# A change to a kernel

A Trainium2 kernel in Tile. Each change is traced through the code before it is run; then its result is given, and at the end why.

## The inputs

From the reference program:

~~~python
D_MODEL = 1024
BATCH = 1
SEQ = 512
DEPTH = 2
HEAD_DIM = 64
CONV_CH = 256
CONV_WIDTH = 3
HGRN_HEADS = 4
HGRN_DK = 64
HGRN_DV = 64
HGRN_QK = HGRN_HEADS * HGRN_DK
HGRN_WIDTH = HGRN_HEADS * HGRN_DV
CHUNK = 64
FOX_HEADS = 8
FOX_WIDTH = FOX_HEADS * HEAD_DIM
Q_BLOCK = 128
MIX_WIDTH = CONV_CH + HGRN_WIDTH + FOX_WIDTH
MIX_IN_SIZES = (CONV_CH, CONV_CH, CONV_CH,
                HGRN_QK, HGRN_QK, HGRN_WIDTH, HGRN_WIDTH,
                FOX_WIDTH, FOX_WIDTH, FOX_WIDTH, FOX_HEADS)
MIX_IN = sum(MIX_IN_SIZES)
D_FF = 2816
EPS = 1e-6
MASK_VALUE = -1e30
kernel_name = "hybrid_parallel_conv_hgrn2_fox_macaron"
_drawn_inputs = setup_inputs
def setup_inputs(seed: int = 0) -> dict:
    key = jax.random.key(seed)
    ks = jax.random.split(key, 17)
    nrm = jax.random.normal
    f32 = jnp.float32
    return {
        "x": nrm(ks[0], (BATCH, SEQ, D_MODEL), f32),
        "ffn1_norm": 1.0 + 0.02 * nrm(ks[1], (DEPTH, D_MODEL), f32),
        "ffn1_w_in": nrm(ks[2], (DEPTH, D_MODEL, 2 * D_FF), f32) * D_MODEL ** -0.5,
        "ffn1_w_out": nrm(ks[3], (DEPTH, D_FF, D_MODEL), f32) * D_FF ** -0.5,
        "mix_norm": 1.0 + 0.02 * nrm(ks[4], (DEPTH, D_MODEL), f32),
        "w_mix_in": nrm(ks[5], (DEPTH, D_MODEL, MIX_IN), f32) * D_MODEL ** -0.5,
        "conv_w": nrm(ks[6], (DEPTH, CONV_WIDTH, CONV_CH), f32) * CONV_WIDTH ** -0.5,
        "hgrn_lb_logits": nrm(ks[7], (DEPTH, HGRN_QK), f32),
        "hgrn_out_gain": 1.0 + 0.02 * nrm(ks[8], (DEPTH, HGRN_DV), f32),
        "fox_q_gain": 1.0 + 0.02 * nrm(ks[9], (DEPTH, HEAD_DIM), f32),
        "fox_k_gain": 1.0 + 0.02 * nrm(ks[10], (DEPTH, HEAD_DIM), f32),
        "fox_f_bias": 2.0 + 0.5 * nrm(ks[11], (DEPTH, FOX_HEADS), f32),
        "w_mix_out": nrm(ks[12], (DEPTH, MIX_WIDTH, D_MODEL), f32) * MIX_WIDTH ** -0.5,
        "ffn2_norm": 1.0 + 0.02 * nrm(ks[13], (DEPTH, D_MODEL), f32),
        "ffn2_w_in": nrm(ks[14], (DEPTH, D_MODEL, 2 * D_FF), f32) * D_MODEL ** -0.5,
        "ffn2_w_out": nrm(ks[15], (DEPTH, D_FF, D_MODEL), f32) * D_FF ** -0.5,
    }
def setup_inputs(seed=0):
    import zlib
    import numpy as np
    out = dict(_drawn_inputs(seed))
    spreads = {}
    factors = {'ffn1_norm': 3.086,
     'hgrn_out_gain': 6.995,
     'fox_q_gain': 8.0,
     'fox_k_gain': 8.0,
     'ffn2_norm': 5.439}
    for name, (base, spread) in spreads.items():
        noise = np.random.default_rng([zlib.crc32(name.encode()), seed]).standard_normal(out[name].shape)
        drawn = base * np.exp(spread * noise) if base else spread * noise
        out[name] = __import__('jax').numpy.asarray(drawn.astype(out[name].dtype))
    for name, factor in factors.items():
        out[name] = (out[name] * factor).astype(out[name].dtype)
    return out
~~~

## The kernel

This version passes the check below. Parts that the changes do not touch are left out, as marked.

~~~python
from contextlib import ExitStack
import concourse.bass as bass
import concourse.tile as tile
from concourse import mybir
from concourse._compat import with_exitstack
from concourse.masks import make_identity
F32 = mybir.dt.float32
F32R = mybir.dt.float32r
BF16 = mybir.dt.bfloat16
U8 = mybir.dt.uint8
I32 = mybir.dt.int32
AF = mybir.ActivationFunctionType
# ... lines 13 to 15 left out
SILU = "silu_and_others"
NOSYNC = mybir.DependencyInfo(mybir.DependencyClass.NoSync, mybir.DependencyReason.DATA)
BANKS = {"mm": 3, "sc": 2, "pt": 2, "po": 1}
LOOK, LAG = 3, 1
P = 128
T = 512
D = 1024
DEPTH = 2
KD = D // P
FF = 2816
NFF = FF // P
CHUNKS = ((0, 8), (8, 8), (16, 6))
# ... lines 28 to 33 stand in the diff
CH = 64
NCH = T // CH
HD = 64
NH = 8
C_X, C_B, C_C, H_Q, H_F, H_I, H_G = (256 * i for i in range(7))
F_Q, F_K, F_V, F_F = 1792, 2304, 2816, 3328
NEGATIVE = ("P1", "P7", "P4")
SUM = {
    "P2": (1, 0), "P1": (0, 0), "P5": (0, 0), "P6": (0, 0), "P7": (0, 1), "P3": (1, 1), "P4": (0, 0),
}
def plan(covered):
    into = lambda c: [
        ("I", f, p) for f in range(max(covered, c[0]), c[0] + c[1], 2) for p in ORDER_IN
    ]
    outof = lambda c: [("O", (c, g), p) for p in ORDER_OUT for g in range(2)]
    seq = into(CHUNKS[0])
    for c, pattern in ((0, "IIIIO" + "IIO" * 11 + "IOIO"), (1, "IIIIO" + "IOIIO" * 5 + "IOIOO")):
        ii, oo = iter(into(CHUNKS[c + 1])), iter(outof(c))
        seq += [next(ii if k == "I" else oo) for k in pattern]
        assert next(ii, None) is None and next(oo, None) is None
    at = {s: n for n, s in enumerate(seq)}
    N = len(seq)
    todo, lives, loose = {n: [] for n in range(-1, N)}, [], []
    def when(n, rank, *what):
        todo[max(n, -1)].append((rank, what))
    def between(a, b, *what):
        loose.append((max(a, 0), max(b, 0), what))
# ... lines 61 to 67 left out
    for u in dict.fromkeys((k, w) for k, w, _ in seq):
        kind, w = u
        split = {p: at[kind, w, p] - LEAD for p in ORDER_IN}
        begin = {0: split["P1"] - AHEAD_LOAD, 1: split["P2"] - AHEAD_LOAD, 3: split["P4"] - AHEAD_LOAD}
# ... lines 72 to 103 left out
    for c in range(2):
        n0 = {p: at["O", (c, 0), p] for p in ORDER_OUT}
        last = at["I", CHUNKS[c + 1][0] + (4, 2)[c], "P4"] - 1
# ... lines 107 to 115 left out
    for a, b, what in sorted(loose, key=lambda x: (x[1], x[0])):
# ... lines 117 to 127 left out
class Trunk:
    def __init__(self, ctx, tc):
# ... lines 130 to 132 left out
        self.const = ctx.enter_context(tc.tile_pool(name="const", bufs=1))
        self.res = ctx.enter_context(tc.tile_pool(name="res", bufs=1))
        self.wp = ctx.enter_context(tc.tile_pool(name="wp", bufs=1))
        self.ps = ctx.enter_context(
            tc.tile_pool(name="ps", bufs=1, space=bass.MemoryType.PSUM)
# ... lines 138 to 140 left out
        self.ones_mean = self.const.tile([P, P], F32, tag="ones_mean", name="ones_mean")
        nc.vector.memset(self.ones_mean, 1.0 / D)
        self.epsc = self.const.tile([P, 1], F32, tag="epsc", name="epsc")
        nc.vector.memset(self.epsc, EPS)
        self.xT = self.res.tile([P, KD, T], F32, tag="xT", name="xT")
        self.xh, self.xl = [None] * KD, [None] * KD
        self.uid = 0
        self.ntog = 0
        self.tab, self.tab_users = None, []
        self.chain = {}
    def build_consts(self, scratch):
# ... lines 152 to 172 left out
        pt = scratch(I32)[:, :P]
        nc.gpsimd.iota(ft, pattern=[[1, P]], base=0, channel_multiplier=0)
        nc.gpsimd.iota(pt, pattern=[[0, P]], base=0, channel_multiplier=1)
# ... lines 176 to 180 left out
        nc.vector.tensor_tensor(x, ft, pt, op=ALU.bitwise_xor)
# ... lines 182 to 192 left out
        nc.vector.tensor_scalar(self.maskb, later, scalar1=-1e30, scalar2=None, op0=ALU.mult)
        nc.vector.tensor_tensor(self.utri[:, :P], ftf, ptf, op=ALU.is_ge)
        of = scratch(F32)[:, P:]
        nc.vector.memset(of, 1.0)
        nc.vector.tensor_copy(self.utri[:, P:], of)
    def n(self, s):
        self.uid += 1
        return f"{s}_{self.uid}"
    def bank(self, tag):
        return self.ps.tile([P, T], F32, tag=tag, name=self.n(tag), bufs=BANKS[tag])
    def next4(self):
        self.ntog += 1
        return [self.bank(t) for t in (("mm", "mm", "mm", "po"), ("sc", "sc", "pt", "pt"))[self.ntog % 2]]
    def table(self, name):
        p = self.nc.scalar.preload_act_table_set(name)
        for user in self.tab_users:
            self.tc.add_manual_dep(p.ins, user, NOSYNC, reason="table order")
        self.tab_users = []
        self.tab = p.ins.name
    def act(self, out, in_, func, **kw):
        i = self.nc.scalar.activation(out, in_, func, **kw)
        if self.tab is not None:
            self.tc.add_manual_dep(i.ins, self.tab, NOSYNC, reason="table order")
        self.tab_users.append(i.ins.name)
        return i
    def follow(self, engine, i):
# ... lines 219 to 225 stand in the diff
        s3 = st[:, : kk * c].rearrange("p (k c) -> p k c", k=kk)
        at = 0
        for ap in parts:
# ... lines 229 to 239 stand in the diff
        hh, ll = (hl[:, a + skew : a + skew + n] for a in (0, 1024))
        w = n // pieces
        for c in range(0, n, w):
# ... lines 243 to 249 stand in the diff
    def mm3(self, acc, ah, al, bh, bl, first, last, parted=False, keep=False):
        nc = self.nc
        n = bh.shape[-1]
        for c in (slice(0, n // 2), slice(n // 2, n)) if parted else (slice(0, n),):
            i = nc.tensor.matmul(
                acc[:, c], ah, bh[:, c], start=first and c.start == 0, stop=False,
                skip_group_check=True,
            )
            if keep:
                self.follow("p", i)
        nc.tensor.matmul(acc, ah, bl, start=False, stop=False, skip_group_check=True)
        i = nc.tensor.matmul(acc, al, bh, start=False, stop=last, skip_group_check=True)
        if keep:
            self.follow("p", i)
# ... lines 264 to 270 stand in the diff
            if callable(mid) and k == nk - 2:
# ... lines 272 to 279 stand in the diff
                if end
                else [(job, j) for j in range(kk) for job in jobs]
            )
# ... lines 283 to 295 stand in the diff
            yield
    def xact(self, k):
        return self.xh[k], self.xl[k]
    def begin_norm(self, gain_ap):
        nc = self.nc
        self.gain = self.const.tile([P, KD], F32, tag="gain", name=self.n("gain"), bufs=2)
        nc.sync.dma_start(self.gain, gain_ap.rearrange("(k p) -> p k", p=P))
        self.sqacc = None
    def norm_part(self, j, pool, xj=None, part=None):
        nc = self.nc
        if xj is None:
            xj = self.xT[:, j, :]
        if part != 1:
            x2 = self.res.tile([P, 2, T], F32R, tag=f"x{j}", name=self.n("x2"))
            self.xh[j], self.xl[j] = x2[:, 0, :], x2[:, 1, :]
            a = nc.scalar.activation(self.xh[j], xj, AF.Copy, scale=self.gain[:, j : j + 1])
            b = nc.vector.scalar_tensor_tensor(
                out=self.xl[j], in0=xj, scalar=self.gain[:, j : j + 1], in1=self.xh[j],
                op0=ALU.mult, op1=ALU.subtract,
            )
        if part == 0:
            self.follow("a", a)
            self.follow("v", b)
            return
        if j == 0:
            self.sqacc = self.res.tile([P, T], F32, tag="sqa", name=self.n("sqa"))
            nc.scalar.activation(self.sqacc, xj, AF.Square)
# ... lines 323 to 358 stand in the diff
            last = out is not None
            self.ntog += 1
            if last:
                xs = self.turn_x()
            for dg in range(2):
                banks = self.next4()
                def parts(k, kk, dg=dg):
                    r = slice((f0 + k) * P, (f0 + k + kk) * P)
                    return [w_out[r, dg * 512 : (dg + 1) * 512]]
                spans = [slice(c, c + P) for c in (0, 128, 256, 384)]
                self.stream(
                    [
                        (bk, slice(0, T), c) if last else (bk, c, None)
                        for bk, c in zip(banks, spans)
                    ],
                    parts, lambda k: (self.hh[k // 2][:, k % 2, :], self.hl[k // 2][:, k % 2, :]), nf,
                )
                if last:
                    for i in range(4):
                        o = self.xo[dg * 4 + i]
                        nc.vector.scalar_tensor_tensor(
                            out=o, in0=banks[i], scalar=0.5, in1=xs[dg * 4 + i],
                            op0=ALU.mult, op1=ALU.add,
                        )
                        nc.sync.dma_start(out[0, spans[i], dg * T : (dg + 1) * T], o)
                    continue
                for i in range(4):
                    j = dg * 4 + i
                    xj = self.xT[:, j, :]
                    nc.vector.scalar_tensor_tensor(
                        out=xj, in0=banks[i], scalar=0.5, in1=xj,
                        op0=ALU.mult, op1=ALU.add,
# ... lines 391 to 446 stand in the diff
                [P, 4, T // 2], F32, tag=f"r{('0123', '4512')[c][2 * a + b]}", name=self.n("hq")
            )
        return self.hq[c, a, b]
    def hidden(self, out, g, u, other):
        if other:
            return self.nc.vector.scalar_tensor_tensor(
# ... lines 453 to 495 stand in the diff
            return (
                nc.scalar.activation(hi, src, AF.Copy, scale=-1.0),
                nc.vector.scalar_tensor_tensor(
                    out=lo, in0=src, scalar=-1.0, in1=hi, op0=ALU.mult, op1=ALU.subtract
# ... lines 500 to 506 stand in the diff
        A, V, G, S = (lambda i, e=e: self.follow(e, i) for e in "avgs")
        raw, sums, parts, mov = {}, {}, {}, {}
        def src(u, q):
            kind, w = u
            if kind == "I":
                r, c, v = (q % 2) * 512, (q // 2) * FF + w * P, w_in
            else:
                r, c, v = (CHUNKS[w[0]][0] + 4 * (q % 2)) * P, (q // 2) * 512 + w[1] * 256, w_out
            return v[r : r + 512, c : c + 2 * P].rearrange("(k p) c -> p k c", p=P)
        def load(u, q, tag):
            raw[u, q] = t = self.res.tile([P, 4, 2 * P], F32, tag=f"x{tag}", name=self.n("w"))
            S(nc.sync.dma_start(t, src(u, q)))
        def add(u, q, q2):
            G(nc.gpsimd.dma_start(raw[u, q], src(u, q2), accum_op=ALU.add))
        def total(u, name):
            q = lambda i: raw[u, i]
            if name == "S2" and u[0] == "I":
                sums[u] = fp.tile([P, 4, 2 * P], F32, tag="S", name=self.n("S"), bufs=2)
            t, a, b, op = {
                "S1": lambda: (q(2), q(2), q(3), ALU.add),
                "S2": lambda: (sums.get(u, q(2)), q(2), q(0), ALU.add),
                "S3": lambda: (q(0), sums[u], q(3), ALU.subtract),
                "S4": lambda: (q(1), q(1), sums[u], ALU.add),
            }[name]()
            V(nc.vector.tensor_tensor(t, a, b, op=op))
        def prepare(kind, w, p):
            u = kind, w
            t = {
                "P1": lambda: raw[u, 0], "P2": lambda: raw[u, 1], "P5": lambda: raw[u, 2],
                "P6": lambda: sums[u] if kind == "I" else raw[u, 2], "P7": lambda: raw[u, 0],
                "P3": lambda: raw[u, 1] if kind == "I" else raw[u, 2], "P4": lambda: raw[u, 3],
            }[p]()
            src = t.rearrange("p k c -> p (k c)")
            hl = self.wp.tile([P, 2 * 1024 + 64], F32R, tag="hl", name=self.n("hl"), bufs=3)
            hi, lo = (hl[:, a + SKEW_HELD : a + SKEW_HELD + 1024] for a in (0, 1024))
            A(nc.scalar.copy(hi, src))
            parts[u, p] = [a.rearrange("p (k c) -> p k c", k=4) for a in (hi, lo)]
            return lambda: V(nc.vector.tensor_sub(lo, src, hi))
        def moving(c, p):
            hi, lo = (
                fp.tile([P, 4, H], F32R, tag=f"m{w}", name=self.n("m"), bufs=2) for w in "hl"
# ... lines 548 to 554 left out
        def add_second(u):
            G(nc.gpsimd.dma_start(raw[u, 1], sums[u], accum_op=ALU.add))
        do = {
            "load": load, "add": add, "adds": add_second, "total": total, "moving": moving,
            "hidden": total_hidden,
        }
        def product(u, p, bank, start, stop, parted):
            hi, lo = parts.pop((u, p))
            xh, xl = self.xc[p] if u[0] == "I" else mov[u[1][0], p]
            for i in range(2):
                acc, c = bank[:, i * H : (i + 1) * H], slice(i * P, (i + 1) * P)
                for k in range(4):
                    self.mm3(
                        acc, hi[:, k, c], lo[:, k, c], xh[:, k, :], xl[:, k, :],
                        start and i == 0 and k == 0, stop and i == 1 and k == 3,
                        parted and i == 0 and k == 0, True,
                    )
        tmp = lambda tag: fp.tile([P, T], F32, tag=tag, name=self.n(tag), bufs=2)
        pair = lambda t: t.rearrange("p (i t) -> p i t", i=2)
        tags = {0: (0, 3), 1: (5, 1), 2: (4, 2)}
        self.hh, self.hl = [], []
        names = (("mm", "mm", "mm", "po"), ("sc", "sc", "pt", "pt"))
        def run(n):
            for name, args in steps[n]:
                do[name](*args)
        u = seq[0][:2]
        for q in (2, 0, 3, 1):
            raw[u, q] = t = fp.tile(
                [P, 4, 2 * P], F32, tag=("mh", "ml")[q % 2], name=self.n("w"), bufs=2
# ... lines 584 to 602 stand in the diff
            k = {"P2": "c", "P5": "b", "P3": "b"}.get(p, "a")
            if p in new:
                work[u, k] = bank(kind)
            acc = work[u, k]
            product(u, p, acc, p in new, p in ("P2", "P3", "P4"), n == 0)
            rest = prepare(*seq[n + LEAD]) if n + LEAD < len(seq) else None
            if kind == "O":
                c, g = w
                for r, b, f in {
                    "P2": ((0, 0, -0.5),), "P1": ((0, 0, -0.5),), "P5": ((1, 1, -0.5),),
                    "P6": ((0, 1, -0.5),), "P7": ((1, 1, 0.5),), "P3": ((0, 1, 0.5),),
                    "P4": ((1, 0, 0.5),),
                }[p]:
                    xs = self.xT[:, 4 * r + 2 * g : 4 * r + 2 * g + 2, b * H : (b + 1) * H]
                    V(nc.vector.scalar_tensor_tensor(
                        out=xs, in0=pair(acc), scalar=f, in1=xs, op0=ALU.mult, op1=ALU.add
                    ))
            elif p == "P1":
                work[u, "g1"] = g1 = tmp("g1")
                A(nc.scalar.activation(g1, acc, AF.Copy, scale=-1.0))
            elif p == "P2":
                g1 = work[u, "g1"]
                V(nc.vector.tensor_sub(g1, g1, acc))
                A(self.act(g1, g1, AF.Silu))
            elif p == "P6":
                work[u, "g2"] = g2 = tmp("g2")
                A(nc.scalar.activation(g2, acc, AF.Copy, scale=-1.0))
            elif p == "P5":
                work[u, "u2"] = u2 = tmp("u2")
                A(nc.scalar.activation(u2, acc, AF.Copy, scale=-1.0))
            elif p == "P7":
                u2 = work[u, "u2"]
                V(nc.vector.tensor_add(u2, u2, acc))
            elif p == "P3":
                g2 = work[u, "g2"]
                V(nc.vector.tensor_add(g2, g2, acc))
                A(self.act(g2, g2, AF.Silu))
            else:
                g1, g2, u2 = (work[u, x] for x in ("g1", "g2", "u2"))
                c = next(i for i, (f0, nf) in enumerate(CHUNKS) if f0 <= w < f0 + nf)
                if c < 2:
                    a, k = divmod(w - CHUNKS[c][0], 4)
                    for b, g, v in ((1, g2, u2), (0, g1, acc)):
                        V(self.hidden(
                            self.quarter(fp, c, a, b)[:, k : k + 2, :], pair(g), pair(v), a != b
                        ))
                else:
                    q = (w - CHUNKS[c][0]) // 2
                    y = fp.tile([P, 2, T], F32, tag="S", name=self.n("y"), bufs=2)
                    V(nc.vector.tensor_mul(y[:, :, H:], pair(g2), pair(u2)))
                    V(nc.vector.tensor_mul(y[:, :, :H], pair(g1), pair(acc)))
                    hh, hl = (
                        fp.tile([P, 2, T], F32R, tag=f"r{t}", name=self.n("hh")) for t in tags[q]
                    )
                    self.hh.append(hh)
                    self.hl.append(hl)
            if rest is not None:
                rest()
            if kind == "I" and p == "P4" and w >= CHUNKS[2][0]:
# ... lines 662 to 668 stand in the diff
        def take(*shape):
            nonlocal used
            n = shape[0] * (shape[1] if len(shape) > 1 else 1)
            t = scratch[:, used : used + n]
            used += n
            return t.rearrange("p (l r) -> p l r", r=2) if len(shape) > 1 else t
        lg = take(DEPTH, 2)
        nc.sync.dma_start(lg, logits.rearrange("l (r p) -> p l r", p=P))
        m = take(2)
# ... lines 678 to 683 left out
        self.act(e, e, AF.Exp)
# ... lines 685 to 691 left out
        self.lb = self.const.tile([P, DEPTH, 2], F32, tag="lb", name="lb")
        self.lb1 = self.const.tile([P, DEPTH, 2], F32, tag="lb1", name="lb1")
        cum = take(2)
        nc.vector.tensor_copy(cum, e[:, 0, :])
        for l in range(DEPTH):
# ... lines 697 to 700 left out
            nc.vector.tensor_scalar(
                self.lb[:, l, :], d, scalar1=0.0, scalar2=1.0, op0=ALU.max, op1=ALU.min
            )
            nc.vector.tensor_scalar(
                self.lb1[:, l, :], self.lb[:, l, :], scalar1=-1.0, scalar2=1.0,
                op0=ALU.mult, op1=ALU.add,
            )
        one = take(DEPTH, 2)
        nc.vector.tensor_scalar(
            one, self.lb1, scalar1=0.0, scalar2=-1e30, op0=ALU.is_equal, op1=ALU.mult
        )
        nc.vector.tensor_scalar(
            self.lb1, self.lb1, scalar1=2.0**-40, scalar2=None, op0=ALU.max
# ... lines 714 to 720 stand in the diff
        with tc.tile_pool(name=self.n("mix"), bufs=1) as mp:
            col = lambda name, n: mp.tile([P, n], F32, tag=name, name=self.n(name))
            pair = lambda p, tag, dt=F32: [
                p.tile([P, T], dt, tag=f"{tag}{i}", name=self.n(tag)) for i in range(2)
            ]
            self.yh = pair(mp, "cyh", F32R) + [None, None]
            self.yl = [None] * 4
            self.mp = mp
            og, qkg, fb, cw = col("og", 1), col("qkg", 1), col("fb", NH), col("cw", 6)
            as_col = lambda v: v.rearrange("(p o) -> p o", o=1)
            for h in range(2):
                nc.gpsimd.dma_start(og[64 * h : 64 * h + 64, :], as_col(out_gain))
            nc.gpsimd.dma_start(qkg[:64, :], as_col(q_gain))
            nc.gpsimd.dma_start(qkg[64:, :], as_col(k_gain))
            nc.vector.tensor_scalar(qkg[:64, :], qkg[:64, :], scalar1=HD**-0.5, scalar2=None, op0=ALU.mult)
            nc.gpsimd.dma_start(fb, f_bias.partition_broadcast(P))
            for i in range(3):
                nc.gpsimd.dma_start(
                    cw[:, 2 * i : 2 * i + 2], conv_w[i].rearrange("(c p) -> p c", p=P)
                )
            def cols(*spans):
                return lambda k, kk: [w[k * P : (k + kk) * P, a : a + n] for a, n in spans]
            def features_steps(spans, banks, mid=None):
                bs = [self.bank(t) for t in banks]
                yield from self.stream_steps(
                    [(b, c, None) for b, c in zip(bs, FM2)], cols(*spans), self.xact, KD, mid
                )
                return bs
            def features(*args):
                g = features_steps(*args)
                while True:
                    try:
                        next(g)
                    except StopIteration as e:
                        return e.value
            def tokens(a, banks=("mm", "mm")):
                bs = [self.bank(t) for t in banks]
                jobs = []
                for i in range(4):
                    acc = bs[i // 2][:, 256 * (i % 2) : 256 * (i % 2) + 256]
                    jobs.append((acc, slice(0, 256), TOK[i]) + ((False,) if i % 2 else ()))
                yield from self.stream_steps(jobs, cols((a, 256)), self.xact, KD)
                return bs
# ... lines 764 to 769 stand in the diff
                for i in range(2):
                    nc.vector.tensor_mul(z[i], bz[i], inv)
                for i in range(2):
                    nc.vector.tensor_mul(sg[i], bg[i], inv)
                self.table(SILU)
                for i in range(2):
                    self.act(sg[i], sg[i], AF.Silu)
                self.table(LNEXP)
                ib = self.bank("pt")
                for i in range(4):
                    nc.tensor.matmul(
                        ib[:, i : i + 1], inv[0:1, TOK[i]], self.ones_r[0:1, 0:1],
# ... lines 782 to 785 left out
                nc.vector.scalar_tensor_tensor(
                    out=self.inv2, in0=self.invc, scalar=1.0 / HD, in1=self.invc,
                    op0=ALU.mult, op1=ALU.mult,
# ... lines 789 to 791 left out
                for i in range(2):
                    nc.vector.tensor_mul(q[i], bq[i], inv)
# ... lines 794 to 812 left out
                run = [self.hgrn(l, pr, hp, z[pr], q[pr], q2[pr], v, sg[pr], og) for pr in range(2)]
# ... lines 814 to 829 left out
            with tc.tile_pool(name=self.n("at"), bufs=1) as ap_:
# ... lines 831 to 851 left out
                order = [2, 3, 4, 5, 0, 1, 6, 7]
                def rows(k0, a, n):
# ... lines 854 to 856 left out
                def act(k0):
                    return lambda k: (self.yh[order[k0 + k]], self.yl[order[k0 + k]])
                def add(j, bank):
                    nc.vector.tensor_add(self.xT[:, j, :], bank, self.xT[:, j, :])
                def most():
                    for dg in range(4):
                        banks = [self.bank("mm") for _ in range(2)]
# ... lines 864 to 872 left out
                for dg in range(2):
                    banks = self.next4()
# ... lines 875 to 890 left out
        nc.scalar.activation(y, u, AF.Copy, scale=tap(2))
# ... lines 892 to 908 left out
    def hgrn(self, l, pr, hp, z, q, q2, v, sg, og):
# ... lines 910 to 912 left out
        lb, lb1 = self.lb[:, l, pr : pr + 1], self.lb1[:, l, pr : pr + 1]
# ... lines 914 to 927 left out
        self.act(k, t, AF.Exp, bias=lb1)
# ... lines 929 to 974 left out
        A = own("A", [P, 2, 4, P])
        A8 = A.rearrange("p h i t -> p (h i) t")
        for lev in range(7):
# ... lines 978 to 980 left out
            if lev < 2:
# ... lines 982 to 997 left out
                else:
                    m = self.lmask[:, 0, 1::2].unsqueeze(1).to_broadcast([P, 8, P // 2])
                    nc.vector.copy_predicated(A8[:, :, 1::2], m, d.to_broadcast([P, 8, P // 2]))
                    S2 = own("lk", [P, NCH - 1, P])
# ... lines 1002 to 1050 left out
        o, sq, r, t = tmp(), tmp(), tmp(), tmp()
# ... lines 1052 to 1055 left out
        nc.tensor.matmul(mb, self.ones_blk, sq, start=True, stop=True)
        self.act(r, mb, AF.Ln, bias=self.epsc)
        self.act(r, r, AF.Exp, scale=-0.5)
# ... lines 1059 to 1071 left out
        self.act(a, a, AF.Ln, bias=1.0)
# ... lines 1073 to 1090 left out
    def fox_qkv(self, mp, hf, tokens, half):
        nc = self.nc
        qk = mp.tile([P, 4, 4, 2, HD], F32, tag="qk", name=self.n("qk"), bufs=2)
        for w, a in enumerate((F_Q, F_K)):
            for bi, bank in enumerate((yield from tokens(a + 256 * hf, ("mm", "po" if w and not hf else "mm")))):
                src = bank.rearrange("p (i h d) -> p i h d", i=2, h=4)
# ... lines 1097 to 1108 left out
        V = mp.tile([P, 4, 4, 2, HD], F32R, tag="V", name=self.n("V"), bufs=2)
        for bi, bank in enumerate((yield from tokens(F_V + 256 * hf))):
            for i in (2 * bi, 2 * bi + 1):
                src = bank[:, 256 * (i % 2) : 256 * (i % 2) + 256].rearrange("p (h d) -> p h d", d=HD)
# ... lines 1113 to 1143 left out
    def fox_attend(self, pool, hf, qkv, g):
        nc = self.nc
        qk, V = qkv
# ... lines 1147 to 1165 left out
        def values(h, i, PH, PL):
# ... lines 1167 to 1196 left out
        for n, (h, i) in enumerate(items):
# ... lines 1198 to 1203 left out
            if i % 2 == 0:
                PH, PL = (
# ... lines 1206 to 1223 left out
        res, self.xo = [], []
# ... lines 1225 to 1237 left out
    def open_x(self, x, gain, fp, k, loaded=False):
        if not loaded:
            if k == 0:
                self.xb = {j: self.load_x(x, j, fp) for j in (0, 1)}
                self.begin_norm(gain)
            for j in (k, k + 1):
                self.norm_part(j, fp, self.xb[j], 0)
            return
        for j in (k + 2, k + 3):
            if j < KD:
                self.xb[j] = self.load_x(x, j, fp)
        for j in (k, k + 1):
            self.open_rest(j, fp)
    def open_rest(self, j, fp):
        self.nc.vector.tensor_copy(self.xT[:, j, :], self.xb[j])
        self.norm_part(j, fp, self.xb.pop(j), 1)
    def load_x(self, x, j, fp):
        nc = self.nc
        xs = fp.tile([P, T], F32, tag=f"x{'hl'[j % 2]}{j // 2}", name=self.n("xs"))
        xs = xs.rearrange("p (i d) -> p i d", i=4)
        nc.sync.dma_start(xs, x[0, :, j * P : (j + 1) * P].rearrange("(i p) d -> p i d", p=P))
        b = self.bank(("sc", "mm")[self.ntog % 2] if j % 4 < 3 else ("pt", "po")[self.ntog % 2])
        for i in range(4):
            nc.tensor.transpose(b[:, i * P : (i + 1) * P], xs[:, i, :], self.ident)
        return b
@with_exitstack
def trunk_kernel(
    ctx, tc, x, ffn1_norm, ffn1_w_in, ffn1_w_out, mix_norm, w_mix_in, conv_w,
    hgrn_lb_logits, hgrn_out_gain, fox_q_gain, fox_k_gain, fox_f_bias, w_mix_out,
    ffn2_norm, ffn2_w_in, ffn2_w_out, out,
):
    k = Trunk(ctx, tc)
    k.table(LNEXP)
# ... lines 1271 to 1281 stand in the diff
            out=out if l + 1 == DEPTH else None,
        )
_INS = [
    "x", "ffn1_norm", "ffn1_w_in", "ffn1_w_out", "mix_norm", "w_mix_in", "conv_w",
    "hgrn_lb_logits", "hgrn_out_gain", "fox_q_gain", "fox_k_gain", "fox_f_bias",
    "w_mix_out", "ffn2_norm", "ffn2_w_in", "ffn2_w_out",
]
def kernel(**inputs):
    import numpy as np
    import concourse.bacc as bacc
# ... lines 1292 to 1294 left out
    for name in _INS:
        a = np.ascontiguousarray(inputs[name])
        arrays[f"in_{name}_dram"] = a
        args.append(
# ... lines 1299 to 1307 left out
~~~

## The check

Each version is built for the chip and then run in the instruction-level simulator with its race detector on. The run must end, and the outputs must be finite and agree with the reference within bounds. A version can fail by a data race, a semaphore race, a deadlock, NaN or inf, wrong values, a read of memory that it has not written, or a refusal by the build. The simulator fills memory that was never written with NaN and refuses most reads of bytes that still belong to an earlier tile. Tile gives a tile its slot at its first write; tiles of one tag take their slots in the order in which the code first writes them, while other ready work may be reordered; a deadlock over slots is found when the kernel is built. The race detector takes semaphore waits and drains, with what follows from them, as order. Queue order serves between TensorE's matmuls and transposes, except in the row-tile case below; on another engine it does not order a compute instruction's write after an earlier compute instruction's read, whatever the distance. It also counts as data races, when nothing orders them, two engines on one PSUM bank and 32-partition quadrant, reads included; two matmuls from different row tiles of one tiling mode into one bank and quadrant; and two Pool instructions in which different Q7 cores both read or both write the same 16 partitions, the cores being counted from each operand's start partition. A wait on an engine's compute instruction covers its earlier compute instructions. Most reads of SBUF or PSUM bytes last written under another tensor's name are refused, padding included.

## Change 1, to the kernel above

~~~diff
--- before.py
+++ after.py
@@ -28,6 +28,19 @@
 ORDER_IN = ("P1", "P2", "P6", "P5", "P7", "P3", "P4")
 ORDER_OUT = ("P2", "P1", "P5", "P6", "P7", "P3", "P4")
 LEAD = 3
+ENTRY = {
+    4: {
+        3: "sum of squares", 5: "norm, x 0 0", 6: "P1, x 1 0", 7: "x 0 1, + 0 0 0 1, P2", 8: "P5, x 1 1",
+        9: "clear 0, + 0 0 1 1", 10: "P6, sum, clear 1, values 0, values 1, + 0 1 1 1, P7",
+        11: "P3", 12: "clear 2, values 2, + 0 0 1 0, P4", 14: "clear 3, values 3",
+    },
+    6: {
+        5: "sum of squares", 7: "norm, x 0 0", 8: "x 1 0, clear 0, clear 1", 9: "x 0 1, P1, + 0 0 0 1",
+        10: "P2, values 0, values 1, x 1 1", 11: "P5, clear 2, + 0 0 1 1", 12: "P6, values 2, sum, clear 3",
+        13: "values 3, + 0 1 1 1, P7", 14: "P3", 15: "+ 0 0 1 0, P4", 16: "clear 4, values 4",
+        18: "clear 5, values 5",
+    },
+}
 AHEAD_LOAD, AHEAD_SUM = 4, 4
 SKEW_HELD, SKEW_MOVING = 16, 48
 EPS = 1e-6
@@ -219,7 +232,7 @@
         if engine in self.chain:
             self.tc.add_manual_dep(i.ins, self.chain[engine], NOSYNC, reason="given order")
         self.chain[engine] = i.ins.name
-    def granule(self, parts, kk, ahead=True, skew=0):
+    def granule(self, parts, kk, ahead=True, skew=0, keep=False):
         nc = self.nc
         c = sum(ap.shape[1] for ap in parts)
         st = self.wp.tile([P, 1024], F32, tag="st", name=self.n("st"), bufs=2)
@@ -229,11 +242,11 @@
             w = ap.shape[1]
             nc.sync.dma_start(s3[:, :, at : at + w], ap.rearrange("(k p) c -> p k c", p=P))
             at += w
-        with self.tc.high_priority() if ahead else ExitStack():
-            hi, lo = self.parted(st[:, : kk * c], 1 if ahead else kk, skew)
+        with self.tc.high_priority() if ahead and not keep else ExitStack():
+            hi, lo = self.parted(st[:, : kk * c], 1 if ahead else kk, skew, keep)
         h3, l3 = (a.rearrange("p (k c) -> p k c", k=kk) for a in (hi, lo))
         return [(h3[:, i, :], l3[:, i, :]) for i in range(kk)]
-    def parted(self, src, pieces=1, skew=0):
+    def parted(self, src, pieces=1, skew=0, keep=False):
         nc = self.nc
         n = src.shape[1]
         hl = self.wp.tile([P, 2 * 1024 + 64], F32R, tag="hl", name=self.n("hl"), bufs=3)
@@ -243,7 +256,7 @@
             hi, lo = hh[:, c : c + w], ll[:, c : c + w]
             a = nc.scalar.copy(hi, src[:, c : c + w])
             b = nc.vector.tensor_sub(lo, src[:, c : c + w], hi)
-            if pieces > 1:
+            if pieces > 1 or keep:
                 self.follow("a", a)
                 self.follow("v", b)
         return hh, ll
@@ -264,7 +277,7 @@
     def stream(self, *args, **kw):
         for _ in self.stream_steps(*args, **kw):
             pass
-    def stream_steps(self, jobs, parts_of, act, nk, mid=None, pre=None):
+    def stream_steps(self, jobs, parts_of, act, nk, mid=None, pre=None, deal=None):
         k = 0
         while k < nk:
             kk = min(2, nk - k)
@@ -272,8 +285,10 @@
                 mid()
             if pre is not None:
                 pre(k)
+            if deal is not None:
+                deal(k)
             skew = SKEW_MOVING if jobs[0][2] is not None and jobs[0][0].shape[-1] < T else 0
-            rows = self.granule(parts_of(k, kk), kk, pre is None, skew)
+            rows = self.granule(parts_of(k, kk), kk, pre is None, skew, deal is not None)
             end = k + kk == nk
             order = (
                 [(job, j) for job in jobs for j in range(kk)]
@@ -283,13 +298,11 @@
             for n, ((acc, cols, toks, *more), j) in enumerate(order):
                 if pre is not None and n == len(order) // 2:
                     pre(k, True)
-                if isinstance(mid, tuple) and (k, len(order) // 2) == (mid[0], n):
-                    mid[1]()
                 ah, al = act(k + j)
                 hi, lo = rows[j]
                 first, last = k + j == 0 and not more, end and j == kk - 1
                 if toks is None:
-                    self.mm3(acc, hi[:, cols], lo[:, cols], ah, al, first, last)
+                    self.mm3(acc, hi[:, cols], lo[:, cols], ah, al, first, last, False, deal is not None)
                 else:
                     self.mm3(acc, ah[:, toks], al[:, toks], hi[:, cols], lo[:, cols], first, last)
             k += kk
@@ -323,36 +336,38 @@
         else:
             sq = pool.tile([P, T], F32, tag=self.tt, name=self.n("sq"), bufs=self.tb)
             nc.scalar.activation(sq, xj, AF.Square)
-            nc.vector.tensor_add(self.sqacc, self.sqacc, sq)
+            nc.gpsimd.tensor_add(self.sqacc, self.sqacc, sq)
     def rsqrt(self, out, v, r, t):
         nc = self.nc
-        self.act(t, r, AF.Square)
-        nc.vector.scalar_tensor_tensor(out=t, in0=v, scalar=EPS, in1=t, op0=ALU.add, op1=ALU.mult)
-        nc.vector.tensor_scalar(t, t, scalar1=-0.5, scalar2=1.5, op0=ALU.mult, op1=ALU.add)
-        nc.vector.tensor_mul(out, r, t)
+        return [
+            ("a", self.act(t, r, AF.Square)),
+            ("v", nc.vector.scalar_tensor_tensor(
+                out=t, in0=v, scalar=EPS, in1=t, op0=ALU.add, op1=ALU.mult
+            )),
+            ("v", nc.vector.tensor_scalar(t, t, scalar1=-0.5, scalar2=1.5, op0=ALU.mult, op1=ALU.add)),
+            ("v", nc.vector.tensor_mul(out, r, t)),
+        ]
     def end_norm(self, bank, pool):
-        nc = self.nc
-        nc.tensor.matmul(bank, self.ones_mean, self.sqacc, start=True, stop=True)
+        self.sum_norm(bank)
+        self.take_norm(bank, pool)
+    def sum_norm(self, bank):
+        return self.nc.tensor.matmul(bank, self.ones_mean, self.sqacc, start=True, stop=True)
+    def take_norm(self, bank, pool):
         r = pool.tile([P, T], F32, tag=self.tt, name=self.n("nr"), bufs=self.tb)
         t = pool.tile([P, T], F32, tag=self.tt, name=self.n("nt"), bufs=self.tb)
         self.table(LNEXP)
-        self.act(r, bank, AF.Ln, bias=self.epsc)
-        self.act(r, r, AF.Exp, scale=-0.5)
+        i = [("a", self.act(r, bank, AF.Ln, bias=self.epsc)), ("a", self.act(r, r, AF.Exp, scale=-0.5))]
         self.inv = self.res.tile([P, T], F32, tag="inv", name=self.n("inv"))
-        self.rsqrt(self.inv, bank, r, t)
+        return i + self.rsqrt(self.inv, bank, r, t)
     def ffn(self, w_in, w_out, next_gain, covered, begin=None, out=None):
         nc = self.nc
         tc = self.tc
         with tc.tile_pool(name=self.n("ffn"), bufs=1) as fp:
             self.tt, self.tb = "g2", 2
             if begin is not None:
-                x, gain, logits = begin
+                x, gain = begin
             self.hq = {}
-            halved = self.halved(fp, w_in, w_out, covered)
-            finish = self.cover(fp, w_in, covered, begin, halved)
-            for n, _ in enumerate(halved):
-                if n in (1, 3):
-                    finish(n // 2)
+            self.cover(fp, w_in, w_out, covered, begin)
             f0, nf = CHUNKS[-1]
             if next_gain is not None:
                 self.begin_norm(next_gain)
@@ -391,56 +406,74 @@
                     )
                     if next_gain is not None:
                         self.norm_part(j, fp)
-    def cover(self, fp, w_in, covered, begin, then):
+    def cover(self, fp, w_in, w_out, covered, begin):
         nc = self.nc
         if begin is not None:
-            x, gain, logits = begin
+            x, gain = begin
+        A, V = (lambda i, e=e: self.follow(e, i) for e in "av")
+        norm, tiles, values = [], [], {}
+        halved = self.halved(fp, w_in, w_out, covered, lambda n: deal(n))
+        def clear(t):
+            gi = fp.tile([P, T], F32, tag="g2", name=self.n("gi"), bufs=2)
+            ui = fp.tile([P, T], F32, tag="u2", name=self.n("ui"), bufs=2)
+            pg, pu = tiles[t]
+            V(nc.vector.tensor_mul(gi, pg, self.inv))
+            V(nc.vector.tensor_mul(ui, pu, self.inv))
+            A(self.act(gi, gi, AF.Silu))
+            values[t] = gi, ui
+        def value(t):
+            a, k = divmod(t, 4)
+            gi, ui = values.pop(t)
+            for b in range(2):
+                V(self.hidden(
+                    self.quarter(fp, 0, a, b)[:, k, :],
+                    *(v[:, 256 * b : 256 * b + 256] for v in (gi, ui)), a != b,
+                ))
+        def deal(n):
+            for what in filter(None, ENTRY[covered].get(n, "").split(", ")):
+                name, *at = what.split()
+                at = [int(v) if v.isdigit() else v for v in at]
+                if what == "sum of squares":
+                    norm.append(self.bank("pt" if self.ntog % 2 == 0 else "po"))
+                    self.follow("p", self.sum_norm(norm[0]))
+                elif name == "norm":
+                    for e, i in self.take_norm(norm[0], fp):
+                        self.follow(e, i)
+                    self.table(SILU)
+                    self.signs()
+                elif name == "x":
+                    self.normalise(fp, *at)
+                elif name == "+":
+                    x, y = (self.xn[tuple(v)] for v in (at[:2], at[2:]))
+                    V(nc.vector.tensor_add(x, x, y))
+                elif name == "clear":
+                    clear(*at)
+                elif name == "values":
+                    value(*at)
+                elif name == "sum":
+                    self.first_sum()
+                else:
+                    self.operand(fp, name)
         for f in range(0, covered, 2):
             banks = self.next4()
             def parts(k, kk, f=f):
                 r = slice(k * P, (k + kk) * P)
                 return [w_in[r, f * P : (f + 2) * P], w_in[r, FF + f * P : FF + (f + 2) * P]]
-            opening = f == 0
-            def norm():
-                self.end_norm(self.bank("pt" if self.ntog % 2 == 0 else "po"), fp)
-                self.xparts = self.halves_of_x(fp)
-                for _ in range(2 if begin is not None else 7):
-                    next(self.xparts)
+            opening = f == 0 and begin is not None
             self.stream(
                 [(bk, slice(c, c + P), None) for bk, c in zip(banks, (0, 256, 128, 384))],
-                parts, self.xact, KD,
-                (2, norm) if opening and begin is None else None,
-                (lambda *a: self.open_x(x, gain, fp, *a)) if opening and begin else None,
-            )
-            if opening and begin is not None:
+                parts, self.xact, KD, None,
+                (lambda *a: self.open_x(x, gain, fp, *a)) if opening else None,
+                None if opening else (lambda k, f=f: deal(2 * f + k // 2)),
+            )
+            tiles += [banks[:2], banks[2:]]
+            if opening:
                 nt = iter(["xh4", "xl4", "xh5", "xl5", "xh6", "xl6", "r2", "r3", "r4", "r5"])
                 self.build_consts(lambda dt: fp.tile([P, T], dt, tag=next(nt), name=self.n("c")))
-                self.lower_bounds(logits, fp.tile([P, T], F32, tag="g1", name=self.n("lb"), bufs=2))
-                norm()
-            if f == 2:
-                for _ in self.xparts:
-                    pass
-            if f + 4 == covered or f + 2 == covered:
-                next(then)
-            if opening:
-                self.table(SILU)
-            def finish(i, f=f, banks=banks):
-                self.finish(fp, f, i, banks[2 * i], banks[2 * i + 1], f + 2 == covered)
-            if f + 2 < covered:
-                for i in range(2):
-                    finish(i)
-        return finish
-    def finish(self, fp, f, i, pg, pu, keep):
-        nc = self.nc
-        gi = fp.tile([P, T], F32, tag="g2", name=self.n("gi"), bufs=2)
-        ui = fp.tile([P, T], F32, tag="u2", name=self.n("ui"), bufs=2)
-        A, V = ((lambda i, e=e: self.follow(e, i)) if keep else (lambda i: i) for e in "av")
-        V(nc.vector.tensor_mul(gi, pg, self.inv))
-        V(nc.vector.tensor_mul(ui, pu, self.inv))
-        A(self.act(gi, gi, AF.Silu))
-        a, k = divmod(f + i, 4)
-        for b in range(2):
-            V(self.hidden(self.quarter(fp, 0, a, b)[:, k, :], *(t[:, 256 * b : 256 * b + 256] for t in (gi, ui)), a != b))
+            if f + 4 == covered:
+                next(halved)
+        for _ in halved:
+            pass
     def quarter(self, fp, c, a, b):
         if (c, a, b) not in self.hq:
             self.hq[c, a, b] = fp.tile(
@@ -453,43 +486,31 @@
                 out=out, in0=g, scalar=-1.0, in1=u, op0=ALU.mult, op1=ALU.mult
             )
         return self.nc.vector.tensor_mul(out, g, u)
-    def halves_of_x(self, fp):
-        nc = self.nc
+    def signs(self):
+        self.ngain = self.const.tile([P, KD], F32, tag="ngain", name=self.n("ngain"))
+        self.nc.vector.tensor_scalar(
+            self.ngain, self.gain, scalar1=-1.0, scalar2=None, op0=ALU.mult
+        )
+        self.xn, self.xc = {}, {}
+    def normalise(self, fp, a, b):
         H = T // 2
-        self.ngain = self.const.tile([P, KD], F32, tag="ngain", name=self.n("ngain"))
-        nc.scalar.activation(self.ngain, self.gain, AF.Copy, scale=-1.0)
-        X = {}
-        for a, b in ((0, 0), (1, 0), (1, 1), (0, 1)):
-            X[a, b] = t = fp.tile([P, 4, H], F32, tag=f"r{2 + 2 * a + b}", name=self.n("xn"))
-            for k in range(4):
-                i = 4 * a + k
-                nc.vector.scalar_tensor_tensor(
-                    out=t[:, k, :], in0=self.xT[:, i, b * H : (b + 1) * H],
-                    scalar=(self.gain if a == b else self.ngain)[:, i : i + 1],
-                    in1=self.inv[:, b * H : (b + 1) * H], op0=ALU.mult, op1=ALU.mult,
-                )
-        q = lambda a, b: X[a, b]
-        add = lambda x, y: nc.vector.tensor_add(q(*x), q(*x), q(*y))
-        self.xc = {}
-        def part(name):
-            c = ORDER_IN.index(name)
-            src = q(*SUM[name])
-            hi, lo = (
-                fp.tile([P, 4, H], F32R, tag=f"x{w}{c}", name=self.n("xc")) for w in "hl"
-            )
-            self.two(hi, lo, src, name in NEGATIVE)
-            self.xc[name] = hi, lo
-        yield part("P1")
-        add((0, 0), (0, 1))
-        yield part("P2")
-        yield part("P3")
-        yield part("P5")
-        add((0, 0), (1, 1))
-        add((0, 1), (1, 1))
-        yield part("P6")
-        add((0, 0), (1, 0))
-        yield part("P7")
-        yield part("P4")
+        t = fp.tile([P, 4, H], F32, tag=f"r{2 + 2 * a + b}", name=self.n("xn"))
+        for k in range(4):
+            i = 4 * a + k
+            self.follow("v", self.nc.vector.scalar_tensor_tensor(
+                out=t[:, k, :], in0=self.xT[:, i, b * H : (b + 1) * H],
+                scalar=(self.gain if a == b else self.ngain)[:, i : i + 1],
+                in1=self.inv[:, b * H : (b + 1) * H], op0=ALU.mult, op1=ALU.mult,
+            ))
+        self.xn[a, b] = t
+    def operand(self, fp, name):
+        c = ORDER_IN.index(name)
+        hi, lo = (
+            fp.tile([P, 4, T // 2], F32R, tag=f"x{w}{c}", name=self.n("xc")) for w in "hl"
+        )
+        a, v = self.two(hi, lo, self.xn[SUM[name]], name in NEGATIVE)
+        self.follow("a", a), self.follow("v", v)
+        self.xc[name] = hi, lo
     def two(self, hi, lo, src, other):
         nc = self.nc
         if other:
@@ -500,7 +521,7 @@
                 ),
             )
         return nc.scalar.copy(hi, src), nc.vector.tensor_sub(lo, src, hi)
-    def halved(self, fp, w_in, w_out, covered):
+    def halved(self, fp, w_in, w_out, covered, deal):
         nc = self.nc
         H = T // 2
         seq, steps = plan(covered)
@@ -584,19 +605,18 @@
             )
             S(nc.sync.dma_start(t, src(u, q)))
         add(u, 2, 3)
+        self.first_sum = lambda: total(u, "S2")
         yield
-        total(u, "S2")
-        for s in seq[: LEAD - 1]:
-            prepare(*s)()
-        run(-1)
-        yield
-        prepare(*seq[LEAD - 1])()
         ring = {"I": (self.ntog + 1) % 2, "O": self.ntog % 2}
         used = {"I": 0, "O": 0}
         work = {}
         def bank(kind):
             used[kind] += 1
             return self.bank(names[ring[kind]][(used[kind] - 1) % 4])
+        for n, s in enumerate(seq[:LEAD]):
+            deal(2 * covered + n)
+            prepare(*s)()
+        run(-1)
         for n, (kind, w, p) in enumerate(seq):
             u = kind, w
             new = ("P1", "P2", "P5")
@@ -662,7 +682,7 @@
                 A(nc.scalar.copy(hh, y))
                 V(nc.vector.tensor_sub(hl, y, hh))
             run(n)
-            yield
+            deal(2 * covered + LEAD + n)
     def lower_bounds(self, logits, scratch):
         nc = self.nc
         used = 0
@@ -714,7 +734,7 @@
         )
         self.act(self.lb1, self.lb1, AF.Ln)
         nc.vector.tensor_add(self.lb1, self.lb1, one)
-    def mix(self, l, w, w_out, conv_w, out_gain, q_gain, k_gain, f_bias, next_gain):
+    def mix(self, l, w, w_out, conv_w, out_gain, q_gain, k_gain, f_bias, next_gain, logits):
         nc, tc = self.nc, self.tc
         FM2 = [slice(0, P), slice(P, 2 * P)]
         TOK = [slice(c, c + P) for c in (0, 128, 256, 384)]
@@ -764,6 +784,8 @@
             with tc.tile_pool(name=self.n("hg"), bufs=1) as hp:
                 self.tt, self.tb = "t", 8
                 bz = features([(H_F, 256)], ("mm", "mm"), lambda: self.end_norm(self.bank("pt"), hp))
+                if l == 0:
+                    self.lower_bounds(logits, hp.tile([P, T], F32, tag="t", name=self.n("lb"), bufs=8))
                 bg = features([(H_G, 256)], ("mm", "po"))
                 inv = self.inv
                 z, q, sg = pair(hp, "z"), pair(hp, "q"), pair(hp, "sg")
@@ -1271,11 +1293,11 @@
     for l in range(DEPTH):
         k.ffn(
             ffn1_w_in[l], ffn1_w_out[l], mix_norm[l], 4 if l else 6,
-            begin=(x, ffn1_norm[0], hgrn_lb_logits) if l == 0 else None,
+            begin=(x, ffn1_norm[0]) if l == 0 else None,
         )
         k.mix(
             l, w_mix_in[l], w_mix_out[l], conv_w[l], hgrn_out_gain[l], fox_q_gain[l],
-            fox_k_gain[l], fox_f_bias[l], ffn2_norm[l],
+            fox_k_gain[l], fox_f_bias[l], ffn2_norm[l], hgrn_lb_logits,
         )
         k.ffn(
             ffn2_w_in[l], ffn2_w_out[l], ffn1_norm[l + 1] if l + 1 < DEPTH else None, 4,
~~~

### Trace

1. The hunks in order.
 - `ENTRY` is added: for 4 and 6 covered tiles, a table from a step number to names of work.
 - `granule` and `parted` get `keep`, which chains the split copies on "a" and "v" and drops high priority (tags `st`, `hl`).
 - `stream_steps` gets `deal`, called before each granule; the `mid` tuple goes, and `mm3` is chained on "p".
 - `norm_part`: the running sum moves to `nc.gpsimd.tensor_add` (tag `sqa`).
 - `rsqrt`, `end_norm`: split into `sum_norm` (a matmul into a PSUM bank) and `take_norm` (tags `g2`, `inv`).
 - `ffn`, `cover`: `finish` is replaced by `clear` and `value` through `deal`; touched are tags `g2`, `u2` and the tags mm, sc, pt, po.
 - `halves_of_x` becomes `signs`, `normalise`, `operand` (tags `ngain`, `r2` to `r5`, `xh`, `xl`).
 - `halved`: one yield, then `deal` between steps.
 - `lower_bounds` moves into `mix` at l == 0, with scratch of tag `t`.

2. The sum on Pool. `nc.gpsimd.tensor_add(self.sqacc, self.sqacc, sq)` has `sqacc` from `res` and `sq` from an SBUF pool, both F32 and [P, T]. No operand is in PSUM, so the engine can reach all of them. Output and inputs start at partition 0, so each Q7 core stays on its own 16 partitions, and Tile sets the semaphores. Legal.

3. The step numbers. With `k` = 0, 2, 4, 6 the call is `deal(2 * f + k // 2)`. For covered 4, f=0 gives 0..3 and f=2 gives 4..7; then `deal(2 * covered + n)` gives 8, 9, 10, and `deal(2 * covered + LEAD + n)` goes on from 11. For covered 6, f=0 has `deal` None because `opening` is true; f=2 gives 4..7, f=4 gives 8..11, then 12, 13, 14, and 15 onwards. No key is skipped: the lowest key of table 6 is 5.

4. Covered 4, PSUM banks. Question: can the norm bank block the stream? "sum of squares" has key 3, in f=0 at k=6. If `ntog` is even there, f=0 holds mm, mm, mm, po and the norm takes pt, which f=0 does not use. f=2 then needs sc, sc, pt, pt; its second pt waits until the norm bank has been read. Those reads are Ln and the first `scalar_tensor_tensor` at key 5. On chains "a" and "v" they stand behind the split copies of granule 4, whose `hl` (3 slots) needs only earlier matmuls. None of them needs the waiting matmul, so the wait ends. With `ntog` odd, f=0 holds sc, sc, pt, pt, the norm takes po, and f=2's `banks[3]` waits on po in the same way. Closed by the placing of key 3 inside f=0.

5. Covered 6, the first FFN: `4 if l else 6` with l=0, `begin` set. `self.ntog = 0` in `__init__`; the only changes visible are in `next4` and the increment before the last chunk's output stage, which comes later. At f=0 `next4` makes `ntog` = 1 and returns index 1: sc, sc, pt, pt. `load_x` agrees: with `ntog` 1 it uses mm and po. `tiles += [banks[:2], banks[2:]]` gives tile 0 = (sc, sc) and tile 1 = (pt, pt). `BANKS` allows two pt slots, so both are now full.

6. Who frees them? The readers of tile 1's banks are in `clear(1)`: `nc.vector.tensor_mul(gi, pg, self.inv)` and `nc.vector.tensor_mul(ui, pu, self.inv)`. That is key 8 of table 6, in the f=4 stream. Nothing else reads tile 1; the former `finish(i)`, which ran after an `inv` made in f=0, is gone. `self.inv` is written by `rsqrt` in `take_norm`, key 7.

7. Where does the norm get its bank? Key 5 is f=2, k=2. By then f=2 has called `next4`: `ntog` = 2, index 0, banks mm, mm, mm, po. `self.bank("pt" if self.ntog % 2 == 0 else "po")` therefore picks pt. This is the third pt tile of this phase, and both slots still belong to f=0's `banks[2]` and `banks[3]`.

8. Is there an escape? The third pt tile gets its slot at its first write, the `sum_norm` matmul. That slot comes free only when an earlier pt tile's last accessor, in `clear(1)`, is done. `clear(1)` needs `inv`; `inv` needs `self.act(r, bank, AF.Ln, ...)`, which reads the norm bank; that needs the `sum_norm` matmul. The cycle is closed: matmul, Ln, `inv`, `clear(1)`, pt slot, matmul. Taking po would not have helped, as f=2's `banks[3]` holds it until `clear` of tile 3, which needs `inv` too. By the Trainium skill's PSUM page a partition has 8 banks, and 3+2+2+1 = 8 are all live with unnormalised sums from f=2's first granule on.

9. Could a reordering save it? Tiles of tag pt are first written in code order, so the norm bank cannot go ahead of f=0's two banks, and `clear(1)` cannot run before its data dependency `inv`. The chain `self.follow("p", ...)` also puts f=2's later matmuls behind the stuck one. In the earlier version `norm()` for the opening ran straight after f=0's stream, with `ntog` = 1, so it took po while f=2's banks were unwritten; that placing is what the table lost.

10. The remaining places. `g2` in covered 4: clear 0, 1, 2, P6's tile, clear 3 over two slots; values 0 and 1 at key 10 and values 2 at key 12 come before each reuse. `self.xn` and `self.xc` are made in `signs` before the first `normalise`. The operands appear in the order P1, P2, P5, P6, P7, P3, P4, each before its product. `first_sum` is set before the yield that `next(halved)` reaches at f + 4 == covered, ahead of its key. `lower_bounds` in `mix` writes `lb` and `lb1` before `hgrn` reads them. No other fault is found.

11. Weighing. The cycle of step 8 hangs on no schedule choice; it arises in the first FFN on every build, before any value can be wrong. The forecast is a deadlock over the pt slots of PSUM, found when the kernel is built.

Verdict before the run: it deadlocks (chance of passing: 4 in 100).

### Result

The version deadlocked.

~~~text
DeadlockException: Deadlock detected!
Tile w_120_749 (needed by I-750, InstDMACopy from kernel.py::539) is waiting for a slot of tag 'x0' of pool 'res' (bufs=1); all of that tag's slots are held by x2_11_101.
Tile gain_658_5334 (needed by I-5335, InstDMACopy from kernel.py::315) is waiting for a slot of tag 'gain' of pool 'const' (bufs=2); all of that tag's slots are held by gain_10_99, gain_361_3422.
Tile st_93_601 (needed by I-602, InstDMACopy from kernel.py::243) is waiting for a slot of tag 'st' of pool 'wp' (bufs=2); all of that tag's slots are held by st_73_503, st_88_561.
Tile pt_63_423 (needed by I-424, InstMatmult from kernel.py::354) is waiting for a slot of tag 'pt' of pool 'ps' (bufs=2); all of that tag's slots are held by pt_4_83, pt_5_84.
If the tiles on a line above must be live at the same time, raise bufs= for their tag or give some of them another tag.
  line 1326, in kernel: with tile.TileContext(nc) as tc:
~~~

## Trying a fix

Steps 5 to 8 found it: pt_63 is key 5's norm bank, pt_4 and pt_5 are f=0's uncleared tile 1. The x0, gain and st lines queue behind it. Step 9's placing is the cure: sum after f=0's stream, taking po, and its readers early.

~~~diff
--- before.py
+++ after.py
@@ -36,5 +36,5 @@
     },
     6: {
-        5: "sum of squares", 7: "norm, x 0 0", 8: "x 1 0, clear 0, clear 1", 9: "x 0 1, P1, + 0 0 0 1",
+        3: "sum of squares", 5: "norm", 7: "x 0 0", 8: "x 1 0, clear 0, clear 1", 9: "x 0 1, P1, + 0 0 0 1",
         10: "P2, values 0, values 1, x 1 1", 11: "P5, clear 2, + 0 0 1 1", 12: "P6, values 2, sum, clear 3",
         13: "values 3, + 0 1 1 1, P7", 14: "P3", 15: "+ 0 0 1 0, P4", 16: "clear 4, values 4",
@@ -471,4 +471,5 @@
                 nt = iter(["xh4", "xl4", "xh5", "xl5", "xh6", "xl6", "r2", "r3", "r4", "r5"])
                 self.build_consts(lambda dt: fp.tile([P, T], dt, tag=next(nt), name=self.n("c")))
+                deal(3)
             if f + 4 == covered:
                 next(halved)
~~~

With `ntog` 1 the norm takes po, last used by the transposed x whose squares the sum needs. The po tile of f=2 waits for key 5's readers, which need only granule 4's split copies, one of three `hl` slots. Key 8 then clears sc and pt before f=4 writes them. No tile is added. A second fault hidden by the deadlock, in the new tables or left-out lines, is the remaining risk. Chance of passing: 83 in 100.

The patched version passed the check.

The run confirms the sum's place after f = 0's stream; the patched version was not run on a chip. The patch cures the fault by taking a free bank. In the first FFN it puts `sum_norm` before f = 2's stream, where the change had it inside, and f = 2's fourth bank now waits for the norm's readers. Moving "norm" to key 5 was not tested alone, so its need is unproven. The code shows no second place to mend.

## Why change 1 failed

A tile of a full PSUM tag is written only after an earlier holder's last read, so a norm bank must not wait for sums that its own result has to clear. The rule comes from the slots of `BANKS` and Tile's release after the last accessor.

The kernel before the change kept to it: its opening `norm()` ran after f = 0's stream and before f = 2's `next4`, while `ntog` was still 1 and po was free.

On a chip. The build stops while the instructions are being ordered, so no program exists and nothing reaches a chip.

The trace in hindsight. Steps 5 to 8 decide the case and hold against the runs. Step 8's count, 3 + 2 + 2 + 1 = 8 banks live, holds on recounting, and so does its remark that po was no way out at key 5. Po is a way out at f = 0's end, the placing that step 9 names, and the patched version passes with it. Step 10's list of `g2` tiles leaves out the two of `take_norm`, which come first and are last read at key 5.

To carry over. When a reduction's PSUM bank is moved in a stream, list the tiles already holding its tag's slots and check that at least one slot comes free for it without that reduction's own result, separately for each phase and each parity of the bank toggle.
